# A change to a kernel

A Trainium2 kernel in raw Bass. Each change is traced through the code before it is run; then its result is given, and at the end why.

## The inputs

From the reference program:

~~~python
D_MODEL = 1024
BATCH = 1
SEQ = 1024
DEPTH = 2
GRID_W = 64
CTX_LEN = 256
N_BRANCH = 4
BR_WIDTH = 256
MLA_HEADS = 4
MLA_NOPE = 64
MLA_ROPE = 32
MLA_V = 64
MLA_Q_LORA = 256
MLA_KV_LORA = 128
GMLP_GROUPS = 4
GMLP_CHUNK = 128
DIFF_HEADS = 4
DIFF_D = 32
DN_HEADS = 4
DN_DK = 64
DN_DV = 64
DN_CONV = 3
DN_CHUNK = 64
Q_BLOCK = 128
ROPE_BASE = 10000.0
LN_EPS = 1e-6
DEEPNORM_ALPHA = (2 * DEPTH) ** 0.25
DEEPNORM_BETA = (8 * DEPTH) ** -0.25
MLA_COLS = MLA_Q_LORA + MLA_KV_LORA + MLA_ROPE
GMLP_COLS = 2 * BR_WIDTH
DIFF_COLS = 3 * DIFF_HEADS * 2 * DIFF_D
DN_COLS = 3 * BR_WIDTH + 4 * DN_HEADS
GATE_COLS = N_BRANCH * BR_WIDTH
IN_COLS = MLA_COLS + GMLP_COLS + DIFF_COLS + DN_COLS + GATE_COLS
IN_SPLITS = [MLA_COLS, MLA_COLS + GMLP_COLS, MLA_COLS + GMLP_COLS + DIFF_COLS,
             MLA_COLS + GMLP_COLS + DIFF_COLS + DN_COLS]
kernel_name = "hybrid_mla_gmlp_diff_deltanet_prefix"
~~~

The reference program's inputs, by name, type and shape:

~~~text
x: float32 [1, 1024, 1024]
c: float32 [1, 1024]
ctx: float32 [1, 256, 1024]
c_ctx: float32 [1024]
w_mod: float32 [2, 1024, 3072]
b_mod: float32 [2, 3072]
w_in: float32 [2, 1024, 3504]
mla_q_norm: float32 [2, 256]
mla_w_uq: float32 [2, 256, 384]
mla_kv_norm: float32 [2, 128]
mla_w_ukv: float32 [2, 128, 512]
gmlp_ln_g: float32 [2, 256]
gmlp_w_s: float32 [2, 4, 128, 128]
gmlp_b_s: float32 [2, 4, 128]
diff_lq1: float32 [2, 32]
diff_lk1: float32 [2, 32]
diff_lq2: float32 [2, 32]
diff_lk2: float32 [2, 32]
diff_norm_g: float32 [2, 64]
dn_conv_w: float32 [2, 3, 768]
dn_a_log: float32 [2, 2, 4]
dn_dt_bias: float32 [2, 2, 4]
dn_norm_g: float32 [2, 64]
w_gate: float32 [2, 4, 1024, 1024]
w_branch: float32 [2, 4, 256, 1024]
w_out: float32 [2, 1024, 1024]
ln_g: float32 [2, 1024]
ln_b: float32 [2, 1024]
~~~

## The kernel

This version passes the check below. Parts that the changes do not touch are left out, as marked.

~~~python
from contextlib import ExitStack, contextmanager
import concourse.bass as bass
from concourse import mybir
F32 = mybir.dt.float32
F32R = mybir.dt.float32r
ALU = mybir.AluOpType
ACT = mybir.ActivationFunctionType
AX = mybir.AxisListType
ds = bass.ds
P = 128
D = 1024
KD = D // P
CTX, SEQ = 256, 1024
ROWS = CTX + SEQ
NT = ROWS // P
CT = CTX // P
DEPTH = 2
BR = 256
HEADS = 4
NOPE, ROPE = 64, 32
# ... lines 21 to 48 left out
def phase(nc, *names):
    PHASES.append(names)
    sems = [nc.alloc_semaphore(f"{n}_{len(PHASES)}") for n in names]
    with nc.Block() as block:
        yield (block, *sems)
    nc.clear_and_free_semaphores(sems)
    nc.all_engine_barrier()
# ... lines 56 to 61 left out
class Dense:
    SLOTS = 4
# ... lines 64 to 70 left out
        sb = lambda n, s, d=F32: st.enter_context(nc.sbuf_tensor(f"{n}_ds{l}", s, d))
# ... lines 72 to 75 left out
        sems = [nc.alloc_semaphore(f"dense_{n}_{l}") for n in ("w_in", "high", "low", "made", "moved", "stored")]
        self.w_in, self.high, self.low, self.made, self.moved, self.stored = self.sems = sems
        self.q = self.chunk = self.half = self.loaded = 0
        self.start = self.end = 0
        self.rate, self.banks = 0, []
    def free(self):
        assert self.q == self.total and self.chunk == self.units * len(self.chunks) and self.half == 2 * self.units
        self.nc.clear_and_free_semaphores(self.sems)
        self.nc.all_engine_barrier()
    def plan(self, points, rate, banks=(4, 5)):
        assert self.q == self.end and self.chunk * KD == self.end
# ... lines 87 to 93 stand in the diff
        limit = min(self.upto(point), max(self.start, self.end - 2 * KD))
        done = self.end == self.total and point is None
        return 2 * self.units if done else 2 * min(self.units, limit // self.per + self.AHEAD)
    def load(self, sp, point=None, most=None):
        want = min(2 * self.units, self.ready(point) + 1) if most is None else most
        while self.loaded < want:
            u, k = self.loaded // 2, self.loaded % 2 * 4
            m = self.m
            if self.loaded:
                sp.wait_ge(self.low, self.loaded)
            src = m.d_win[self.l, T_GATE + u][:, k:k + 4] if u < 8 else m.d_wmerge[self.l, u - 8][:, k:k + 4]
            sp.dma_start(self.raw[:], src).then_inc(self.w_in, 16)
            self.loaded += 1
    def tensor(self, pe, point=None):
        m, n = self.m, len(self.chunks)
        while self.q < self.upto(point):
# ... lines 110 to 112 left out
            if k == 0 and chunk >= self.start // KD + len(self.banks):
                pe.wait_ge(self.moved, chunk - len(self.banks) + 1)
            if c == 0 and k % 4 == 0:
                pe.wait_ge(self.low, 2 * u + k // 4 + 1)
            s = (2 * u + k // 4) % self.SLOTS
            mm = split_products(pe, m.ps[:, self.bank(chunk), 0:width], self.wh[:, s, k % 4],
                                self.wl[:, s, k % 4], m.hh[:, k, at:at + width], m.hl[:, k, at:at + width],
                                k == 0, k == KD - 1)
# ... lines 121 to 126 stand in the diff
            chunk = self.chunk
# ... lines 128 to 132 left out
            act.activation(self.out[:, 0:width], m.ps[:, self.bank(chunk), 0:width], ACT.Copy).then_inc(self.moved, 1)
# ... lines 134 to 136 left out
    def cut(self, pool, point=None):
        n = len(self.chunks)
        while self.half < self.ready(point):
            u, s = self.half // 2, self.half % self.SLOTS
            pool.wait_ge(self.w_in, 16 * (self.half + 1))
            if u >= self.AHEAD:
                pool.wait_ge(self.made, (u - self.AHEAD + 1) * n)
            pool.tensor_copy(self.wh[:, s], self.raw[:]).then_inc(self.high, 1)
            pool.wait_ge(self.high, self.half + 1)
            pool.tensor_tensor(self.wl[:, s], self.raw[:], self.wh[:, s].bitcast(F32), ALU.subtract).then_inc(self.low, 1)
            self.half += 1
# ... lines 148 to 151 left out
        sb = lambda n, s, d=F32: st.enter_context(nc.sbuf_tensor(f"{n}_mod{l}", s, d))
# ... lines 153 to 177 left out
                def turn(s):
                    pe.wait_ge(rows_copied, s + 1)
                    for t in range(TOGETHER):
                        at = 2 * (s * TOGETHER + t)
                        mm = pe.transpose(m.ps[:, 7, at:at + 2], rows[:, s, t * P:(t + 1) * P], m.ident[0:2, 0:2])
                    return mm
# ... lines 184 to 212 left out
    SLOTS = 3
    src = m.d_x if l == 0 else m.d_x1
    with ExitStack() as st:
        sb = lambda n, s, d=F32: st.enter_context(nc.sbuf_tensor(f"{n}_ln{l}", s, d))
# ... lines 217 to 307 left out
        sb = lambda n, s, d=F32: st.enter_context(nc.sbuf_tensor(f"{n}_{name}{l}", s, d))
# ... lines 309 to 330 left out
                def cut(i, s):
                    eng.wait_ge(w_in[s], i * 16 + 16)
                    if e == 0:
                        eng.wait_ge(made, i * (2 * n) + (s + 1) * n)
                        eng.activation(wh[:, s], w[:, s], ACT.Copy).then_inc(w_high, 1)
                    else:
                        eng.wait_ge(w_high, i * 2 + (s + 1))
                        eng.tensor_tensor(wl[:, s], w[:, s], wh[:, s].bitcast(F32), ALU.subtract).then_inc(w_low, 1)
# ... lines 339 to 373 left out
    def tensor(pe):
        for n, t in enumerate(tiles):
            pe.wait_ge(y_ready, n + 1)
            if n >= 2:
                pe.wait_ge(copied, n - 1)
            for b in range(2):
                mm = pe.transpose(m.ps[:, 6 + n % 2, b * P:(b + 1) * P], y_rows(t)[:, b * P:(b + 1) * P], m.ident)
            mm.then_inc(turned, 1)
# ... lines 382 to 386 left out
        at = tiles[0] * P
# ... lines 388 to 393 left out
    fill = m.dense
    fill.plan(len(fill.chunks), KD)
    with ExitStack() as st:
        sb = lambda n, s, d=F32: st.enter_context(nc.sbuf_tensor(f"{n}_gm{l}", s, d))
# ... lines 398 to 404 left out
        y_t = sb("y_t", [P, 2, ROWS])
# ... lines 406 to 503 left out
def normalise_columns(nc, m, l, name, out, tiles, ones, factor, mean, gain, chunks=CHUNKS, rate=4):
    with ExitStack() as st:
        sb = lambda n, s, d=F32: st.enter_context(nc.sbuf_tensor(f"{n}_{name}{l}", s, d))
        steps = [(grp, c) for grp in tiles for c in range(len(chunks))]
        wide = max(len(g) for g in tiles)
        fill = m.dense
# ... lines 510 to 513 left out
        with phase(nc, "squared", "summed", "rooted", "inverted", "scaled") as (
# ... lines 515 to 519 left out
            def _(pool):
                for n, (grp, c) in enumerate(steps):
# ... lines 522 to 524 left out
                    for a, j in enumerate(grp):
                        x = out[:, j, at:at + width]
                        ins = pool.tensor_tensor(sq[:, n % 2, a, 0:width], x, x, ALU.mult)
                    ins.then_inc(squared, 1)
                    fill.cut(pool, n)
                fill.cut(pool)
            @block.tensor
            def _(pe):
                for n, (grp, c) in enumerate(steps):
# ... lines 534 to 568 left out
def rotate_columns(nc, m, l, name, items, rate):
    steps = [(x, c) for x in items for c in (1, 2)]
    fill = m.dense
    fill.plan(len(steps), rate)
    with ExitStack() as st:
        sb = lambda n, s, d=F32: st.enter_context(nc.sbuf_tensor(f"{n}_{name}{l}", s, d))
# ... lines 575 to 578 left out
        with phase(nc, "table_in", "swapped", "with_sin", "with_cos", "rotated") as (
# ... lines 580 to 603 left out
            def _(pool):
                pool.wait_ge(table_in, 32)
                for n, (x, c) in enumerate(steps):
                    at, width = CHUNKS[c]
                    q = x.shape[0]
                    if n >= 2:
                        pool.wait_ge(rotated, n - 1)
                    pool.tensor_tensor(b[0:q, n % 2], x[:, at:at + width], cos[0:q, 0, at - CTX:at - CTX + width],
                                       ALU.mult).then_inc(with_cos, 1)
                    fill.cut(pool, n)
                fill.cut(pool)
            @block.vector
            def _(dve):
                dve.wait_ge(table_in, 32)
                for n, (x, c) in enumerate(steps):
# ... lines 619 to 630 left out
        sb = lambda n, s, d=F32: st.enter_context(nc.sbuf_tensor(f"{n}_ex{l}", s, d))
# ... lines 632 to 634 left out
        for at, width in CHUNKS:
# ... lines 636 to 670 left out
def place_rotated(nc, m, l, raw, q, k, qr):
    with phase(nc, "done") as (block, done):
        @block.scalar
        def _(act):
            for h in range(HEADS):
                act.activation(k[NOPE:QK, h], raw[0:ROPE, 3], ACT.Copy)
        @block.vector
# ... lines 678 to 688 stand in the diff
    on_dve = [g for g in range(G) if g not in on_act]
# ... lines 690 to 728 stand in the diff
                return (i - 1, h - LAG + HEADS) if i else None
# ... lines 730 to 732 left out
            def _(sp):
                for i in range(n_tiles):
                    for h in range(HEADS if maps == 2 else 0):
                        g = i * HEADS + h
                        if g >= 1:
                            sp.wait_ge(staged, 2 * g)
                        at = 2 * (h % 2)
# ... lines 740 to 748 stand in the diff
                if maps == 1:
                    sp.wait_ge(stored, 16 * n_tiles)
            @block.gpsimd
# ... lines 752 to 764 stand in the diff
                            pool.tensor_copy(qs[:, g % 3], q_raw[:]).then_inc(q_high, 1)
                            pool.wait_ge(q_high, g + 1)
                            for rows in (slice(ROPE, 2 * ROPE), slice(3 * ROPE, 4 * ROPE)):
# ... lines 768 to 774 stand in the diff
                def turn(i, h, g):
                    at, count = groups[g]
                    u = i * HEADS + h
                    if maps == 1:
# ... lines 779 to 796 stand in the diff
                    if on_act:
                        pe.wait_ge(moved_a, (u + 1) * len(on_act))
                    if on_dve:
# ... lines 800 to 805 stand in the diff
                                           v[:, b, h * HD:(h + 1) * HD], pt[:, h, b],
                                           start=b == 0, stop=b == key_tiles - 1)
                    mm.then_inc(valued, 1)
                    if p == PAIRS - 1 and maps == 1:
                        pe.wait_ge(kept, i + 1)
                        for h in range(HEADS):
# ... lines 812 to 852 stand in the diff
                def move(i, h, gs):
                    u = i * HEADS + h
                    for g in gs:
                        at, count = groups[g]
                        dve.wait_ge(turned, u * G + (g + 1))
# ... lines 858 to 864 stand in the diff
                def finish(i):
                    dve.wait_ge(valued, (i + 1) * PAIRS)
                    out = y_t[:, :, cols(i)]
                    o = values.rearrange("p (b c) -> p b c", b=2)
                    if maps == 1:
                        dve.wait_ge(by_ready, i + 1)
                        dve.tensor_tensor(out, o, by[:].rearrange("p (b c) -> p b c", b=2), ALU.mult).then_inc(y_done, 1)
                    else:
                        dve.tensor_copy(out, o).then_inc(y_done, 1)
                def keep(i):
                    dve.wait_ge(inverse, (i + 1) * HEADS)
                    if i:
                        dve.wait_ge(spread, i)
                    dve.tensor_copy(own[:], inv[:, :, 0]).then_inc(kept, 1)
                def mix(i, h):
# ... lines 880 to 884 left out
                    dve.scalar_tensor_tensor(out=mx[:, h, 1:2], in0=inv[:, h, 1:2], scalar=total[:, h, 0:1], in1=neg_lam,
                                             op0=ALU.mult, op1=ALU.mult).then_inc(inverse, 1)
                    dve.wait_ge(inverse, u + 1)
# ... lines 888 to 932 stand in the diff
                    u = i * HEADS + h
                    for g in gs:
                        at, count = groups[g]
                        act.wait_ge(turned, u * G + (g + 1))
# ... lines 937 to 943 stand in the diff
                    act.wait_ge(y_done, i + 1)
                    act.activation(by[:], scales, ACT.Copy).then_inc(by_ready, 1)
# ... lines 946 to 960 stand in the diff
                                    act.wait_ge(turned, (i * HEADS + (h - 1)) * G)
                                else:
# ... lines 963 to 977 stand in the diff
        y_t = sb("y_t", [P, 2, ROWS])
# ... lines 979 to 990 left out
        qs = sb("qs", [QK, HEADS, P])
        e = sb("e", [P, 2, 1, ROWS])
        pt = work[:].rearrange("p h (b c) -> p h b c", c=P)
# ... lines 994 to 1000 stand in the diff
    raw = [qk[:], spare]
# ... lines 1002 to 1046 left out
def differential_attention(nc, m, l):
# ... lines 1048 to 1050 left out
    with ExitStack() as st:
        sb = lambda n, s, d=F32: st.enter_context(nc.sbuf_tensor(f"{n}_da{l}", s, d))
        y_t = sb("y_t", [P, 2, ROWS])
        tot = sb("tot", [P, NT, HEADS])
        qk = sb("qk", [P, 4, ROWS])
        lam = sb("lam", [P, 2])
        project(nc, m, l, T_DIFF, 4, qk, CHUNKS, "pd")
        rotate_columns(nc, m, l, "rd", [qk[:, j] for j in range(4)], rate=4)
        with ExitStack() as st2:
            sb2 = lambda n, s, d=F32: st2.enter_context(nc.sbuf_tensor(f"{n}_da{l}", s, d))
# ... lines 1061 to 1066 left out
            stack_maps(nc, m, l, qk, kk, spare, few[:, 0:4 * ROPE], lam,
                       few[:, 4 * ROPE:6 * ROPE].rearrange("p (a c) -> p a c", a=2), lam_init)
# ... lines 1069 to 1075 stand in the diff
    fill = m.dense
    fill.plan(len(steps), 6)
    with ExitStack() as st:
        sb = lambda n, s, d=F32: st.enter_context(nc.sbuf_tensor(f"{n}_{name}{l}", s, d))
# ... lines 1080 to 1083 left out
        with phase(nc, "gain_in", "gained", "tot_sq", "squared", "summed", "rooted", "inverted", "scaled", "stored") as (
                block, gain_in, gained, tot_sq, squared, summed, rooted, inverted, scaled, stored):
            @block.sync
            def _(sp):
                for half in range(2):
                    sp.dma_start(gain[half * HD:(half + 1) * HD], m.d_bvec[l, gain_at:gain_at + HD].rearrange("(p a) -> p a", a=1)
                                 ).then_inc(gain_in, 16)
                fill.load(sp, len(steps) // 2)
                for n, (j, at, width) in enumerate(steps):
                    sp.wait_ge(scaled, n + 1)
                    sp.dma_start(m.d_y[:, 2 * branch + j, at:at + width], y_t[:, j, at:at + width]).then_inc(stored, 16)
                fill.load(sp)
                sp.wait_ge(stored, 16 * len(steps))
            @block.gpsimd
            def _(pool):
                for n, (j, at, width) in enumerate(steps):
                    if n >= 2:
                        pool.wait_ge(summed, n - 1)
                    x = y_t[:, j, at:at + width]
                    pool.tensor_tensor(sq[:, n % 2, 0:width], x, x, ALU.mult).then_inc(squared, 1)
                    fill.cut(pool, n)
                fill.cut(pool)
            @block.tensor
            def _(pe):
                if tot is not None:
                    pe.wait_ge(tot_sq, 1)
# ... lines 1110 to 1152 left out
        fill = m.dense
# ... lines 1154 to 1219 left out
        sb = lambda n, s, d=F32: st.enter_context(nc.sbuf_tensor(f"{n}_dg{l}", s, d))
# ... lines 1221 to 1228 left out
        last = sb("last", [P, NT, MAPS])
        bc = lambda v: v.rearrange("p (a c) -> p a c", a=1).to_broadcast([P, NT, MAPS])
        row_t = sb("rows", [NT * MAPS, 3, P])
        flat = lambda v: v[:].rearrange("p t h -> p (t h)")
        fill = m.dense
# ... lines 1234 to 1306 left out
def delta_rule(nc, m, l, qkv, kv, o, g):
# ... lines 1308 to 1312 left out
    POINTS = 13
    fill = m.dense
    fill.plan(STEPS * POINTS, 1)
    with ExitStack() as st:
        sb = lambda n, s, d=F32: st.enter_context(nc.sbuf_tensor(f"{n}_dr{l}", s, d))
# ... lines 1318 to 1336 left out
        with phase(nc, "loaded", "cleared", *[f"{n}{'fb'[d]}" for n in names for d in range(2)]) as (
# ... lines 1338 to 1427 left out
            def _(pe):
# ... lines 1429 to 1457 left out
                def joined(s, b):
                    for d in range(2):
# ... lines 1460 to 1466 left out
                        for h in range(HEADS):
                            for a in range(2):
                                mm = pe.matmul(level(d)[half(a), h * HD:(h + 1) * HD], A[d][half(a), h, half(a)],
                                               T[d][half(a), h, half(a)], start=True, stop=True)
                        mm.then_inc(sem["v_made"][d], 1)
                        if b == 3 and s + 1 < STEPS:
                            for e in range(2):
                                pe.wait_ge(sem["s_ready"][e], s + 2)
                        if b > 0:
                            for h in range(HEADS):
# ... lines 1477 to 1488 left out
                def outer_joined(s):
                    for d in range(2):
                        pe.wait_ge(sem["t_new"][d], 2 * JOINS * (s + 1))
                    for h in range(HEADS):
                        for d in range(2):
                            mm = pe.matmul(level(d)[half(1 - d), h * HD:(h + 1) * HD], A[d][half(d), h, half(1 - d)],
                                           T[d][half(d), h, half(d)], start=True, stop=True)
                            if h == HEADS - 1:
                                mm.then_inc(sem["vo_made"][d], 1)
                    if s + 1 < STEPS and wants(s + 1):
                        for d in range(2):
                            pe.wait_ge(sem["pt_ready"][d], nth(s + 1) + 1)
                    for d in range(2):
# ... lines 1502 to 1671 left out
                def scores(s):
                    for d in range(2):
                        for par in range(2):
                            dve.wait_ge(sem["gram"][par], s + 1)
                        dve.wait_ge(sem["e_beta"][d], s + 1)
                        dve.tensor_tensor(by_half(R[d][:, 1]), scores_of(d), by_half(R[d][:, 1]), ALU.mult).then_inc(sem["s_ready"][d], 1)
# ... lines 1678 to 1759 left out
def delta_net(nc, m, l):
    tiles = range(0 if l < DEPTH - 1 else CT, NT)
    with ExitStack() as st:
        sb = lambda n, s, d=F32: st.enter_context(nc.sbuf_tensor(f"{n}_dn{l}", s, d))
        g = Gates()
        g.gam, g.eg, g.kd, g.beta, g.be = (sb(n, [P, NT, MAPS]) for n in ("gam", "eg", "kd", "beta", "be"))
        g.last = sb("glast", [P, NT, 2, 2])
# ... lines 1767 to 1775 left out
        delta_rule(nc, m, l, qkv, kv, o, g)
        normalise_turned(nc, m, l, "nh", 3, o, None, tiles[0], B_DNN, 1.0)
def apply_gates(nc, m, l, yh, yl):
    fill = m.dense
    fill.plan(40, 3 * KD, (0, 1, 2, 3))
    pieces = [(j, at, width) for j in range(8) for at, width in fill.chunks]
    with ExitStack() as st:
        sb = lambda n, s, d=F32: st.enter_context(nc.sbuf_tensor(f"{n}_ag{l}", s, d))
        gate = sb("gate", [P, 2, 512])
        y = sb("y", [P, 2, 512])
        with phase(nc, "in0", "in1", "silu", "gated", "y_high", "y_low") as (block, in0, in1, silu, gated, y_high, y_low):
            into = [in0, in1]
            @block.sync
            def _(sp):
                sp.wait_ge(fill.stored, 16 * 8 * len(fill.chunks))
                for n, (j, at, width) in enumerate(pieces):
                    if n >= 2:
                        sp.wait_ge(y_low, n - 1)
                    sp.dma_start(gate[:, n % 2, 0:width], m.d_raw[:, j, at:at + width]).then_inc(into[n % 2], 16)
                    sp.dma_start(y[:, n % 2, 0:width], m.d_y[:, j, at:at + width]).then_inc(into[n % 2], 16)
                    fill.load(sp, max(n - 1, 0))
                fill.load(sp)
            @block.scalar
            def _(act):
                for n, (j, at, width) in enumerate(pieces):
                    act.wait_ge(into[n % 2], 32 * (n // 2 + 1))
                    act.activation(gate[:, n % 2, 0:width], gate[:, n % 2, 0:width], ACT.Silu).then_inc(silu, 1)
                    act.wait_ge(gated, n + 1)
                    act.activation(yh[:, j, at:at + width], y[:, n % 2, 0:width], ACT.Copy).then_inc(y_high, 1)
                    fill.move(act, n)
                fill.move(act)
            @block.vector
            def _(dve):
                for n, (j, at, width) in enumerate(pieces):
                    own = y[:, n % 2, 0:width]
                    dve.wait_ge(silu, n + 1)
                    dve.tensor_tensor(own, own, gate[:, n % 2, 0:width], ALU.mult).then_inc(gated, 1)
                    dve.wait_ge(y_high, n + 1)
                    dve.tensor_tensor(yl[:, j, at:at + width], own, yh[:, j, at:at + width].bitcast(F32), ALU.subtract
                                      ).then_inc(y_low, 1)
            @block.tensor
            def _(pe):
                fill.tensor(pe)
            @block.gpsimd
            def _(pool):
                fill.cut(pool)
def merge(nc, m, l):
# ... lines 1823 to 1825 left out
    with ExitStack() as st:
        sb = lambda n, s, d=F32: st.enter_context(nc.sbuf_tensor(f"{n}_mg{l}", s, d))
        yh = sb("yh", [P, 2 * 4, ROWS], F32R)
        yl = sb("yl", [P, 2 * 4, ROWS], F32R)
# ... lines 1830 to 1833 left out
        LOGITS, TERMS = 5, 2
# ... lines 1835 to 1871 left out
                def cut(f):
                    act.wait_ge(w_in, 16 * (f + 1))
                    if f >= 2:
                        act.wait_ge(branched, (f - 1) * 4 * n_c)
                    act.activation(wh[:, f % 2], w[:], ACT.Copy).then_inc(w_high, 1)
# ... lines 1877 to 1897 left out
                def cut(f):
                    dve.wait_ge(w_high, f + 1)
                    dve.tensor_tensor(wl[:, f % 2], w[:], wh[:, f % 2].bitcast(F32), ALU.subtract).then_inc(w_low, 1)
# ... lines 1901 to 1932 left out
    src = m.d_x if l == 0 else m.d_x1
    wo_h, wo_l = m.hh[:, :, 0:D], m.hl[:, :, 0:D]
    with ExitStack() as st:
        sb = lambda n, s, d=F32: st.enter_context(nc.sbuf_tensor(f"{n}_ou{l}", s, d))
# ... lines 1937 to 1942 left out
        gate = sb("gate", [P, 2, D])
# ... lines 1944 to 1987 left out
                def high(n):
                    act.wait_ge(a_in[n % 2], 16 * (n // 2 + 1))
                    if n >= 2:
                        act.wait_ge(made, n - 1)
                    act.activation(ah[:, n % 2], acc[:, n % 2], ACT.Copy).then_inc(a_high, 1)
# ... lines 1993 to 2025 left out
                def low(n):
                    dve.wait_ge(a_high, n + 1)
                    dve.tensor_tensor(al[:, n % 2], acc[:, n % 2], ah[:, n % 2].bitcast(F32), ALU.subtract
                                      ).then_inc(a_low, 1)
# ... lines 2030 to 2068 left out
    m.d_y = nc.dram_tensor("branches", [P, 8, ROWS], F32, kind=kind).ap()
    m.d_rows = nc.dram_tensor("decay_rows", [3, NT * MAPS, P], F32, kind=kind).ap()
    m.d_raw = nc.dram_tensor("gate_sums", [P, 40, ROWS], F32, kind=kind).ap()
# ... lines 2072 to 2074 left out
        sb = lambda n, s, d=F32: st.enter_context(nc.sbuf_tensor(n, s, d))
        m.ps = st.enter_context(nc.psum_tensor("ps", [P, 8, 512], F32))
        const = sb("const", [P, 3, P])
        m.ident, m.ones, m.blocks = const[:, 0], const[:, 1], const[:, 2]
# ... lines 2079 to 2081 left out
        m.scale = sb("scale", [P, KD, 2])
# ... lines 2083 to 2158 left out
    at = np.arange(SEQ, dtype=np.float32)
# ... lines 2160 to 2185 left out
~~~

## The check

Each version is built for the chip and then run in the instruction-level simulator with its race detector on. The run must end, and the outputs must be finite and agree with the reference within bounds. A version can fail by a data race, a semaphore race, a deadlock, NaN or inf, wrong values, a read of memory that it has not written, or a refusal by the build. The simulator fills memory that was never written with NaN and refuses most reads of bytes that still belong to an earlier tile.

## Change 1, to the kernel above

~~~diff
--- before.py
+++ after.py
@@ -87,7 +87,7 @@
         self.start, self.rate, self.banks = self.end, rate, banks
         self.end = min(self.total, -(-(self.start + points * rate) // KD) * KD)
     def upto(self, point):
-        return self.end if point is None else min(self.end, self.start + point * self.rate)
+        return self.end if point is None else min(self.end, self.start + max(point, 0) * self.rate)
     def bank(self, chunk):
         return self.banks[(chunk - self.start // KD) % len(self.banks)]
     def ready(self, point):
@@ -121,6 +121,9 @@
             if k == KD - 1:
                 mm.then_inc(self.made, 1)
             self.q += 1
+    def settled(self, pe):
+        if self.q:
+            pe.wait_ge(self.moved, self.q // KD)
     def move(self, act, point=None):
         m, n = self.m, len(self.chunks)
         while (self.chunk + 1) * KD <= self.upto(point):
@@ -678,11 +681,11 @@
         def _(dve):
             for h in range(HEADS):
                 dve.tensor_copy(q[NOPE:QK, h], qr[h * ROPE:(h + 1) * ROPE, :])
-def attention(nc, m, l, name, branch, q_part, q_raw, k_all, v, y_t, qs, key_tiles, t0, t1, scale, maps, neg_lam, e, pt, rate,
+def attention(nc, m, l, name, branch, q_part, q_raw, k_all, v, y_t, qs, key_tiles, t0, t1, scale, maps, neg_lam, e, pt,
               tot=None):
     keys = key_tiles * P
-    split = keys > 512
-    groups = [(0, 4), (4, 2), (6, 4)] if key_tiles == NT else [(0, CT)]
+    pieces = [(at, min(512, keys - at)) for at in range(0, keys, 512)]
+    groups = [(at, min(4, key_tiles - at)) for at in range(0, key_tiles, 4)]
     G = len(groups)
     n_tiles = t1 - t0
     on_act = [g for g in range(G) if g % 2 == 1 or maps == 2]
@@ -690,39 +693,30 @@
     LAG = 2
     PAIRS = HEADS // 2
     UNITS = HEADS * maps
+    SPOTS = 4
     fill = m.dense
-    fill.plan(n_tiles * UNITS, rate, (5,))
+    fill.plan((n_tiles - 1) * SPOTS, KD // SPOTS, (7,))
     with ExitStack() as st:
         sb = lambda n, s, d=F32: st.enter_context(nc.sbuf_tensor(f"{n}_{name}{l}_{t0}", s, d))
         mx = sb("mx", [P, HEADS, maps])
-        mw = sb("mw", [P, HEADS, maps])
         nmx = sb("nmx", [P, HEADS, maps])
         total = sb("total", [P, HEADS, maps])
         inv = sb("inv", [P, HEADS, maps])
         own = sb("own", [P, HEADS])
         by = sb("by", [P, 2 * P]) if maps == 1 else None
-        with phase(nc, "q_in", "q_high", "staged", "scored_wide", "scored", "maximum", "exp_done", "inverse", "mixed",
+        with phase(nc, "q_in", "q_high", "staged", "scored", "maximum", "exp_done", "inverse", "mixed",
                    "turned", "moved_a", "moved_d", "valued", "y_done", "dve_step", "mixing", "kept", "spread", "by_ready",
                    "stored") as (
-                block, q_in, q_high, staged, scored_wide, scored, maximum, exp_done, inverse, mixed,
+                block, q_in, q_high, staged, scored, maximum, exp_done, inverse, mixed,
                 turned, moved_a, moved_d, valued, y_done, dve_step, mixing, kept, spread, by_ready, stored):
             flat = m.ps[:].rearrange("p b c -> p (b c)")
             values = m.ps[:, 7, 0:2 * P]
             scales = m.ps[:, 7, 2 * P:4 * P]
-            def region(r):
-                return r * (keys if split else 3 * 512)
-            def pieces(r):
-                if not split:
-                    return [], (0, keys)
-                return ([(0, 512), (512, 512)], (1024, 256)) if r == 0 else ([(256, 512), (768, 512)], (0, 256))
-            def wide(r):
-                at = region(r) + pieces(r)[0][0][0]
-                return flat[:, at:at + 1024]
-            def rest(r):
-                at, width = pieces(r)[1]
-                return flat[:, region(r) + at:region(r) + at + width]
-            def turn_bank(g, count):
-                return m.ps[:, 7, BR:BR + count * P] if g == 1 else m.ps[:, 6, 0:count * P]
+            def scores(h, a):
+                at = 3 * 512 * (h % 2 if maps == 1 else a)
+                return flat[:, at:at + keys]
+            def turn_bank(count):
+                return m.ps[:, 6, 0:count * P]
             def earlier(i, h):
                 if h >= LAG:
                     return i, h - LAG
@@ -740,9 +734,8 @@
                         src = m.d_qk[:, h // 2, cols(i)].rearrange("(j r) c -> r j c", r=ROPE)[:, at:at + 2]
                         for a in range(4):
                             sp.dma_start(q_raw[ROPE * a:ROPE * a + ROPE], src).then_inc(q_in, 16)
-                        fill.load(sp, g * maps)
+                    fill.load(sp, SPOTS * (i - 1))
                     if maps == 1:
-                        fill.load(sp, (i + 2) * UNITS)
                         sp.wait_ge(y_done, i + 2)
                         sp.dma_start(m.d_y[:, 2 * branch:2 * branch + 2, cols(i)], y_t[:, :, cols(i)]).then_inc(stored, 16)
                 fill.load(sp)
@@ -752,13 +745,13 @@
             def _(pool):
                 for i in range(n_tiles):
                     for h in range(HEADS):
+                        g = i * HEADS + h
                         if maps == 1:
                             if i:
-                                pool.wait_ge(scored, i * HEADS + h - HEADS + 1)
+                                pool.wait_ge(scored, g - HEADS + 1)
                             slot, src = q_part(h, i + t0)
                             pool.tensor_copy(slot, src).then_inc(staged, 1)
                         else:
-                            g = i * HEADS + h
                             pool.wait_ge(q_in, 64 * (g + 1))
                             if g >= 3:
                                 pool.wait_ge(scored, 2 * (g - 2))
@@ -768,7 +761,7 @@
                                 pool.tensor_tensor(qs[rows, g % 3], q_raw[rows], qs[rows, g % 3].bitcast(F32), ALU.subtract
                                                    ).then_inc(staged, 1)
                             pool.wait_ge(staged, 2 * (g + 1))
-                        fill.cut(pool, (i * HEADS + h) * maps)
+                    fill.cut(pool, SPOTS * (i - 1))
                 fill.cut(pool)
             @block.tensor
             def _(pe):
@@ -779,18 +772,13 @@
                         pe.wait_ge(exp_done, u + 1)
                     else:
                         pe.wait_ge(mixed, u + 1)
-                    if g != 1 and (g == 2 or u > 0):
-                        back, g_last = (0, 0) if g == 2 else (1, G - 1)
-                        movers, moved = (on_act, moved_a) if g_last in on_act else (on_dve, moved_d)
-                        pe.wait_ge(moved, (u - back) * len(movers) + (movers.index(g_last) + 1))
-                    if g == 1 and h == 0:
-                        pe.wait_ge(y_done, i + 1)
-                    elif g == 1:
-                        movers, moved = (on_act, moved_a) if g in on_act else (on_dve, moved_d)
-                        pe.wait_ge(moved, (u - 1) * len(movers) + (movers.index(g) + 1))
+                    last = u * G + g - 1
+                    if last >= 0:
+                        movers, moved = (on_act, moved_a) if last % G in on_act else (on_dve, moved_d)
+                        pe.wait_ge(moved, last // G * len(movers) + movers.index(last % G) + 1)
                     for b in range(count):
                         src = e[:, h % 2, maps - 1, (at + b) * P:(at + b + 1) * P]
-                        mm = pe.transpose(turn_bank(g, count)[:, b * P:(b + 1) * P], src, m.ident)
+                        mm = pe.transpose(turn_bank(count)[:, b * P:(b + 1) * P], src, m.ident)
                     mm.then_inc(turned, 1)
                 def value(i, p):
                     u = i * HEADS + 2 * p + 1
@@ -800,6 +788,7 @@
                         pe.wait_ge(moved_d, (u + 1) * len(on_dve))
                     if p == 0:
                         pe.wait_ge(y_done, i + 1)
+                        fill.settled(pe)
                     for b in range(key_tiles):
                         for h in (2 * p, 2 * p + 1):
                             mm = pe.matmul(values[HD * (h % 2):HD * (h % 2) + HD, p * P:(p + 1) * P],
@@ -812,41 +801,52 @@
                             mm = pe.matmul(scales[HD * (h % 2):HD * (h % 2) + HD, h // 2 * P:(h // 2 + 1) * P],
                                            own[:, h:h + 1].to_broadcast([P, HD]), m.ident, start=True, stop=True)
                         mm.then_inc(spread, 1)
-                def score(i, h, a, at, width):
-                    r = h % 2 if maps == 1 else a
-                    return pe.matmul(flat[:, region(r) + at:region(r) + at + width], qs[:, h] if maps == 1 else qs[:, (i * HEADS + h) % 3, a],
-                                     k_all(h, a)[:, at:at + width],
-                                     start=True, stop=True)
+                def spot(i, point):
+                    if point == 1:
+                        pe.wait_ge(y_done, i + 1)
+                    fill.tensor(pe, SPOTS * i + point)
                 for i in range(n_tiles):
                     for h in range(HEADS):
                         before = earlier(i, h)
+                        if maps == 1:
+                            turns = {0: [0], 1: [1], 2: [2]}
+                        else:
+                            turns = {1: [0], 3: [1], 5: [2]}
                         for a in range(maps):
                             n = (i * HEADS + h) * maps + a
-                            far, near = pieces(h % 2 if maps == 1 else a)
                             if a == 0:
                                 pe.wait_ge(staged, maps * (i * HEADS + h + 1))
                             if n >= 2:
                                 pe.wait_ge(exp_done, n - 1)
-                            for at, width in far:
-                                mm = score(i, h, a, at, width)
-                            if far:
-                                mm.then_inc(scored_wide, 1)
-                            if a == 0 and i and h % 2 == 0:
-                                value(i - 1, h // 2)
-                            for g in range(G) if before else ():
-                                if maps == 1 or (g > 0) == (a > 0):
-                                    turn(*before, g)
-                            fill.tensor(pe, n + 1)
-                            if split and n >= 1:
-                                pe.wait_ge(exp_done, n)
-                            score(i, h, a, *near).then_inc(scored, 1)
-                i = n_tiles
+                            for x, (at, width) in enumerate(pieces):
+                                mm = pe.matmul(scores(h, a)[:, at:at + width],
+                                               qs[:, h] if maps == 1 else qs[:, (i * HEADS + h) % 3, a],
+                                               k_all(h, a)[:, at:at + width], start=True, stop=True)
+                                if x == len(pieces) - 1:
+                                    mm.then_inc(scored, 1)
+                                if h == 2 and i and a == 0 and x == 0:
+                                    value(i - 1, 0)
+                                if x == len(pieces) - 1 and a == 0:
+                                    if h == 3 and i < n_tiles - 1:
+                                        spot(i, 1)
+                                    if h == 0 and i:
+                                        spot(i - 1, 2)
+                                    if h == 1 and i:
+                                        spot(i - 1, 3 if maps == 2 else 4)
+                                if before:
+                                    for g in turns.get(x + a * len(pieces), ()) if G > 1 else ():
+                                        turn(*before, g)
+                            if before and G == 1 and a == maps - 1:
+                                turn(*before, 0)
+                            if h == 1 and i and a == 1:
+                                spot(i - 1, 4)
+                        if h == 2 and i:
+                            value(i - 1, 1)
+                i = n_tiles - 1
                 for h in range(HEADS - LAG, HEADS):
-                    value(i - 1, h - HEADS + LAG) if h % 2 == 0 else None
                     for g in range(G):
-                        turn(i - 1, h, g)
-                fill.tensor(pe)
-                value(i - 1, PAIRS - 1)
+                        turn(i, h, g)
+                    value(i, h - HEADS + LAG)
             @block.vector
             def _(dve):
                 dve.sem_inc(y_done, 1)
@@ -858,7 +858,7 @@
                         if g == 0 and i:
                             dve.wait_ge(valued, i * PAIRS + (h // 2 - 1))
                         dve.tensor_copy(pt[:, h, at:at + count],
-                                        turn_bank(g, count).rearrange("p (b c) -> p b c", b=count)
+                                        turn_bank(count).rearrange("p (b c) -> p b c", b=count)
                                         ).then_inc(moved_d, 1)
                 def invert(h):
                     dve.reciprocal(inv[:, h], total[:, h]).then_inc(inverse, 1)
@@ -888,45 +888,37 @@
                     dve.scalar_tensor_tensor(out=e[:, h % 2, 1], in0=e[:, h % 2, 1], scalar=mx[:, h, 1:2],
                                              in1=e[:, h % 2, 0], op0=ALU.mult, op1=ALU.add).then_inc(mixed, 1)
                 def find(n, h, a):
-                    r = h % 2 if maps == 1 else a
-                    if split:
-                        dve.wait_ge(scored_wide, n + 1)
-                        dve.reduce_max(mw[:, h, a:a + 1], wide(r), AX.X)
                     dve.wait_ge(scored, n + 1)
-                    dve.reduce_max(mx[:, h, a:a + 1], rest(r), AX.X).then_inc(dve_step, 1)
+                    dve.reduce_max(mx[:, h, a:a + 1], scores(h, a), AX.X).then_inc(dve_step, 1)
                     dve.wait_ge(dve_step, n + 1)
-                    if split:
-                        dve.tensor_scalar(nmx[:, h, a:a + 1], mx[:, h, a:a + 1], mw[:, h, a:a + 1], -scale, ALU.max,
-                                          ALU.mult).then_inc(maximum, 1)
-                    else:
-                        dve.tensor_scalar(nmx[:, h, a:a + 1], mx[:, h, a:a + 1], -scale, None, ALU.mult).then_inc(maximum, 1)
+                    dve.tensor_scalar(nmx[:, h, a:a + 1], mx[:, h, a:a + 1], -scale, None, ALU.mult).then_inc(maximum, 1)
                 for i in range(n_tiles):
                     for h in range(HEADS):
                         before = earlier(i, h)
-                        if maps == 1 and i and h == LAG:
+                        if i and h == LAG + 1:
                             finish(i - 1)
                         if before:
-                            move(*before, on_dve)
+                            move(*before, on_dve[:1])
+                        for a in range(maps):
+                            find((i * HEADS + h) * maps + a, h, a)
+                            if a == 0 and maps == 2 and (i or h):
+                                mix(*((i, h - 1) if h else (i - 1, HEADS - 1)))
+                        if before:
+                            move(*before, on_dve[1:])
                             if maps == 1:
                                 invert(before[1])
                         if maps == 1 and i and h == LAG - 1:
                             keep(i - 1)
-                        for a in range(maps):
-                            find((i * HEADS + h) * maps + a, h, a)
-                            if a == 0 and maps == 2 and (i or h):
-                                mix(*((i, h - 1) if h else (i - 1, HEADS - 1)))
-                                if i and h == LAG:
-                                    finish(i - 1)
-                i = n_tiles
+                i = n_tiles - 1
                 if maps == 2:
-                    mix(i - 1, HEADS - 1)
+                    mix(i, HEADS - 1)
                 for h in range(HEADS - LAG, HEADS):
-                    move(i - 1, h, on_dve)
+                    move(i, h, on_dve)
                     if maps == 1:
                         invert(h)
                 if maps == 1:
-                    keep(i - 1)
-                finish(i - 1)
+                    keep(i)
+                finish(i)
             @block.scalar
             def _(act):
                 def move(i, h, gs):
@@ -937,7 +929,7 @@
                         if g == 0 and i:
                             act.wait_ge(valued, i * PAIRS + (h // 2 - 1))
                         act.activation(pt[:, h, at:at + count],
-                                       turn_bank(g, count).rearrange("p (b c) -> p b c", b=count),
+                                       turn_bank(count).rearrange("p (b c) -> p b c", b=count),
                                        ACT.Copy).then_inc(moved_a, 1)
                 def spread_out(i):
                     act.wait_ge(spread, i + 1)
@@ -946,15 +938,16 @@
                 for i in range(n_tiles):
                     for h in range(HEADS):
                         before = earlier(i, h)
-                        if maps == 1 and i and h == LAG:
+                        if i and h == LAG:
+                            fill.move(act, SPOTS * i)
+                        if maps == 1 and i and h == LAG + 1:
                             spread_out(i - 1)
                         if before:
                             move(*before, on_act if maps == 1 else on_act[:1])
                         for a in range(maps):
                             n = (i * HEADS + h) * maps + a
                             if before and a == 1:
-                                move(*before, on_act[1:])
-                            fill.move(act, n)
+                                move(*before, on_act[1:2])
                             act.wait_ge(maximum, n + 1)
                             if i or h >= 2:
                                 if a == maps - 1:
@@ -963,15 +956,15 @@
                                     act.wait_ge(mixed, i * HEADS + (h - 1))
                             if i:
                                 act.wait_ge(inverse, i * HEADS + (h - HEADS + 1))
-                            r = h % 2 if maps == 1 else a
-                            act.activation(e[:, h % 2, a], flat[:, region(r):region(r) + keys], ACT.Exp, bias=nmx[:, h, a:a + 1],
+                            act.activation(e[:, h % 2, a], scores(h, a), ACT.Exp, bias=nmx[:, h, a:a + 1],
                                            scale=scale, accum_out=total[:, h, a:a + 1]).then_inc(exp_done, 1)
-                i = n_tiles
+                        if before and maps == 2:
+                            move(*before, on_act[2:])
+                i = n_tiles - 1
                 for h in range(HEADS - LAG, HEADS):
-                    move(i - 1, h, on_act)
-                fill.move(act)
+                    move(i, h, on_act)
                 if maps == 1:
-                    spread_out(i - 1)
+                    spread_out(i)
 def latent_attention(nc, m, l):
     with ExitStack() as st:
         sb = lambda n, s, d=F32: st.enter_context(nc.sbuf_tensor(f"{n}_la{l}", s, d))
@@ -994,7 +987,7 @@
         for key_tiles, t0, t1 in ((CT, 0, CT), (NT, CT, NT))[l == DEPTH - 1:]:
             attention(nc, m, l, "a", 0, lambda h, t: (qs[:, h], q[:, h, t * P:(t + 1) * P]), None, lambda h, a: k[:, h],
                       v, y_t, qs, key_tiles, t0, t1, QK ** -0.5, 1, None,
-                      e[:, :, :, 0:key_tiles * P], pt, 2)
+                      e[:, :, :, 0:key_tiles * P], pt)
 def stack_maps(nc, m, l, qk, kk, spare, vecs, lam, prod, lam_init):
     fill = m.dense
     fill.plan(MAPS, 6)
@@ -1069,7 +1062,7 @@
             e = qk[:].rearrange("p (s a) c -> p s a c", s=2)
             for key_tiles, t0, t1 in ((CT, 0, CT), (NT, CT, NT))[l == DEPTH - 1:]:
                 attention(nc, m, l, "d", 2, None, q_raw, lambda h, a: kk[:, 2 * h + a], m.dv, y_t, qs, key_tiles, t0, t1,
-                          ROPE ** -0.5, 2, lam[:, 1:2], e[:, :, :, 0:key_tiles * P], pt, 2, tot)
+                          ROPE ** -0.5, 2, lam[:, 1:2], e[:, :, :, 0:key_tiles * P], pt, tot)
         normalise_turned(nc, m, l, "nd", 2, y_t, tot, tiles[0], B_DFN, 1.0 - lam_init)
 def normalise_turned(nc, m, l, name, branch, y_t, tot, first, gain_at, factor):
     steps = [(j, at, width) for at, width in CHUNKS if at >= first * P for j in range(2)]
~~~

### Trace

Step 1, the hunks in order.
- `upto`: negative points are clamped to 0.
- New `settled`: PE waits `moved` at `q // KD`.
- Signature: `rate` is gone. `groups` become (0,4),(4,4),(8,2), or (0,2). `pieces` is a list.
- Plan: (n_tiles-1)*4 points, 2 products each, bank 7. `mw` and `scored_wide` go.
- `scores`: base 0 or 1536. Turns use bank 6 only.
- SP and Pool: `fill.load` and `fill.cut` run once per tile at point 4*(i-1).
- `turn`: one wait on the mover of the previous group.
- `value` gains `settled`. A new `spot` and a new PE order follow.
- DVE: one maximum; `finish` at h=3; moves split around `find`.
- ACT: `fill.move` at h=2, `spread_out` at h=3, moves split in three.
- Both calls drop the rate.

Step 2, clamp and plan. At i=0 the point is -4, and unclamped `upto` would fall below `start`; it now gives `start`. NT case: n_tiles=8, 28 points, 56 products, 7 chunks. CT case: 4 points, 8 products, 1 chunk. Both are multiples of KD=8, so no rounding.

Step 3, does PE finish the plan now that the trailing `fill.tensor(pe)` is gone? Tile i, h=3 does spot(i,1) for i<n_tiles-1. Tile i+1, h=0 does point 2. At h=1, maps=1 goes straight to 4; maps=2 does 3 at a=0 and 4 at a=1. The last is spot(6,4), point 28, which is the end. ACT's `fill.move(act, SPOTS*i)` at i=7 also reaches 28. The assertion in the next `plan` holds.

Step 4, weights. `ready` gives units `limit // per + AHEAD`. The four half slots suggest AHEAD=2, though its line is left out. Chunk i is needed at tile i, h=3; the cut at point 4(i-1) has limit start+8(i-1), at most one unit behind for per 24 or 16. The last chunk starts at start+48 against a limit of start+40: also one unit at most. The cut waits `made` only for chunks below i-1, finished at tile i-1, h=1. SP at maps=1 first waits for finish(i-1) before the load of tile i; Pool has staged all of tile i before its cut, so PE and DVE reach that finish. No circle.

Step 5, scores. 1280 columns from 0 occupy banks 0-2, from 1536 banks 3-5. Pieces 512, 512, 256 each start on a bank boundary. Region reuse waits `exp_done, n-1`, the exponential of n-2, in the same region for both maps values; that exponential waited `maximum`, which follows DVE's `reduce_max`. The removed `exp_done, n` wait protected the old shared middle bank, which no longer exists.

Step 6, bank 6. For u=5, g=0, G=3: last=14, group 2. With maps=1, movers are DVE [0,2], so the wait is 4*2+1+1=10, which is DVE's tenth move. For g=1: last=15, wait 5*2+1=11. For g=2: last=16, ACT's [1], wait 6. One reader at a time, PE only after it. G=1: last=u-1, plain. Widths reach 512 columns, one bank.

Step 7, bank 7: can the open fill sum meet the values? A chunk runs from tile i, h=3 to tile i+1, h=1. Values and scales of tile i are written only in tile i+1, h=2, or, for the last tile, in the drain after the loop. value(i,0) calls `settled`; q is then a multiple of 8 and `moved` is the count of evacuated chunks. ACT's move precedes its other h=2 work. Starting the next chunk waits `y_done, i+1`: that is the initial increment plus finish(0..i-1). For maps=1 that finish waited `by_ready`, so ACT's read of the scales is over too. `first_mm` clears bits of the whole bank × quadrants, as the Trainium skill's PSUM page says, but no sum is open then; the two interleaved value groups lie on partitions 0-63 and 64-127, different quadrants.

Step 8, deadlock, maps=1, G=3, head h. PE: piece 0, turn 0, piece 1, turn 1, piece 2 (`scored`), turn 2. DVE moves group 0 before `find`, so turn 1 can run before `scored`. ACT moves group 1 before its exponential, so turn 2 can run; the exponential's `turned` wait is then met. DVE moves group 2 after `find`; next head's turn 0 waits for that. Sound.

Step 9, maps=2, G=3. Turns fall at indices 1, 3, 5. Turn 0 waits mix(h-2), issued by DVE in head h-1, and group 2 of h-3, moved by ACT at the end of head h-1. ACT moves group 1 before exp(a=1), which lets turn 2 complete and satisfies that exponential's wait.
G=1 is suspicious: ACT at a=0 waits for a turn that PE issues only after the a=1 score. That score needs `exp_done` 2u, the exponential (h-1, a=1), already issued. No circle.

Step 10, tile boundary. value(i-1,0) at h=2 needs moves of (i-1,1), done in tile i-1, h=3. value(i-1,1) at the end of h=2 needs (i-1,3), moved at h=1. Its `kept` wait needs keep(i-1), issued by DVE at h=1 after the fourth invert. ACT's `spread_out` and DVE's `finish` come at h=3, before spot(i,1) is needed. pt[:,0] is overwritten only after `valued` 2i-1, pt[:,2] after 2i. In the drain: turns h=2, value p=0, turns h=3, value p=1; the h=3 move waits 2i, already reached. With maps=1, `total` of (i-1,h) is inverted two heads later and exp(i,h) waits for it.

Step 11, fewer fill products: does `apply_gates` still see `stored` at 16*8*chunks? It needs 24 chunks (192 products) in the first layer, 16 (128) in the second. With three chunks, attention now gives 8+56+8+56=128; before, 16+64+32+128=240. The gMLP gives 24, the rd rotation 32, the map stacking 48, and delta_rule 13 per step; STEPS is unseen, but ten steps already give 130. The bound is passed. In the second layer 112+16+32+48 already exceeds 128. The 960-product plan takes the remainder.

Step 12, names. Calls match the signature, with `tot` last. `rest`, `wide` and `region` have no printed use left. SBUF shrinks by `mw`.

Step 13, weighing. No fault found. The riskiest access is the fill sum in bank 7 beside values and scales; `fill.settled(pe)` and `pe.wait_ge(y_done, i + 1)` in `spot` close it on both sides. Left-out lines of `Dense` and `mix` leave some doubt. The forecast is a pass.

Verdict before the run: it passes the check (chance of passing: 84 in 100).

### Result

The version deadlocked.

~~~text
DeadlockException: Deadlock detected!
simulate(): machine quiescent with 5 timeline(s) still parked — deadlock:
  Core 0: SP waits for DVE, DVE waits for ACT, ACT waits for PE, PE waits for PL, PL waits for SP.
  The program has branches, so an instruction said to be still to come may never run.
  Core 0: SP is stuck at I-9087 (DMACopy, kernel.py:1087): scaled_17 (Sem113) is 5 and must be >= 6. DVE I-9385 (TensorScalarPtr, kernel.py:1141) would add 1, but comes 2 instructions after I-9382, where DVE is stuck.
  Core 0: DVE is stuck at I-9382 (EventSemaphore, just before kernel.py:1138): rooted_17 (Sem111) is 5 and must be >= 6. ACT I-9341 (Activation, kernel.py:1122) would add 1, but comes 1 instruction after I-9340, where ACT is stuck.
  Core 0: ACT is stuck at I-9340 (EventSemaphore, just before kernel.py:1122): summed_17 (Sem110) is 5 and must be >= 6. PE I-9277 (Matmult, kernel.py:1112) would add 1, but comes 9 instructions after I-9268, where PE is stuck.
  Core 0: PE is stuck at I-9268 (EventSemaphore, just before kernel.py:1109): squared_17 (Sem109) is 5 and must be >= 6. PL I-9124 (TensorTensor, kernel.py:1096) would add 1, but comes 3 instructions after I-9119, where PL is stuck.
  Core 0: PL is stuck at I-9119 (EventSemaphore, just before kernel.py:147): dense_w_in_0 (Sem100) is 464 and must be >= 480. SP I-9089 (DMACopy, kernel.py:105) would add 16, but comes 1 instruction after I-9087, where SP is stuck; 50 more instructions would add to it.
~~~

## Trying a fix

`normalise_turned` stops. Pool waits for `w_in` 480 (half 30) with 464, 29 loads, present. SP's next load comes after its store, which waits for `scaled` 6; that needs `squared` 6, behind Pool's cut. SP loads beforehand only to `ready(len(steps) // 2) + 1`. Six steps at rate 6 make point 3 start+18 and point 4 start+24. With three chunks, `per` 24, a start divisible by 24 crosses a unit at point 4, so `cut` wants two halves more against one spare. Starts of 8 or 16 modulo 24 cross earlier. Change 1's `fill.plan((n_tiles - 1) * SPOTS, KD // SPOTS, (7,))` likely moved the start there. SP must load through Pool's last in-loop point before its first blocking store; one line serves every caller.

~~~diff
--- before.py
+++ after.py
@@ -1082,5 +1082,5 @@
                     sp.dma_start(gain[half * HD:(half + 1) * HD], m.d_bvec[l, gain_at:gain_at + HD].rearrange("(p a) -> p a", a=1)
                                  ).then_inc(gain_in, 16)
-                fill.load(sp, len(steps) // 2)
+                fill.load(sp, len(steps) - 1)
                 for n, (j, at, width) in enumerate(steps):
                     sp.wait_ge(scaled, n + 1)
~~~

Every half that Pool's in-loop cuts request is now loaded before SP waits for `scaled`. The load itself waits only for `low`, and no printed wait of Pool needs SP's stores. Half 29 was already cut, so its `made` wait was met and half 30 shares that count. No space is added. The risk is the moved start position in left-out loaders, such as `delta_rule` or `normalise_columns`, where a similar shortage may hide. A pass is likelier than not. Chance of passing: 75 in 100.

The patched version passed the check.

The run confirms that loading through Pool's last in-loop point ends the deadlock, though it was not run on a chip. The patch cures the fault. It gives up some overlap: early stores may now wait until Pool has cut through point 4. `fill.load(sp, n)` inside the loop should also serve and keep that overlap, untried, so the "must" of the try is stricter than the code needs. `per` 24 rests on a left-out line, and so does the start's remainder.

## Why change 1 failed

The deciding rule is in `ready`: it divides an absolute position by `self.per`, so a phase's `start` fixes at which point a new unit falls due. Whatever Pool's cut asks for before a foreground step must be loaded without waiting for that step.

The attention plans shrank by 112 products in layer 0, which is 16 modulo 24. The old start likely left remainder 16, where the unit opens at point 2, inside SP's early load. The code's waits would hang a chip too; the Trainium skill's page on debugging hangs lists unsatisfiable semaphore waits as a cause.

The trace in hindsight. No step visited `normalise_turned`, whose SP and Pool loops were printed in full. Step 4 compared load with cut only inside attention, where both use `SPOTS * (i - 1)`. Step 11 recounted the attention products, 240 down to 128, but only against totals, as if a smaller quota mattered in no other way.

Testing the three remainders of `start` modulo 24 against `fill.load(sp, len(steps) // 2)` and `fill.cut(pool, n)` would have shown the fault at remainder 0. Step 13's "No fault found" and its forecast of a pass are false; they came with no look at load against cut in a later phase. Steps 5, 6 and 7, on the score regions and banks 6 and 7, hold: the patched version passes with those lines unchanged.

To carry over. When a change alters how much shared background work a phase consumes, recheck each later phase at every possible starting remainder: whatever its consumer requests before a foreground step must be loaded without waiting for that step.
